# A change to a kernel

A Trainium2 kernel in raw Bass. Each change is traced through the code before it is run; then its result is given, and at the end why.

## The inputs

From the reference program:

~~~python
D_MODEL = 1024
BATCH = 1
SEQ = 1024
DEPTH = 1
HG_HEADS = 4
HG_DK = 128
HG_DV = 128
HG_WIDTH = HG_HEADS * HG_DK
HG_CHUNK = 64
DA_HEADS = 4
DA_HEAD = 64
DA_VDIM = 2 * DA_HEAD
DA_QK_WIDTH = DA_HEADS * 2 * DA_HEAD
DA_WIDTH = DA_HEADS * DA_VDIM
Q_BLOCK = 128
ROPE_THETA = 10000.0
N_GROUPS = 4
EXPERTS_PER_GROUP = 8
N_EXPERTS = N_GROUPS * EXPERTS_PER_GROUP
TOP_K = 2
D_FF_EXPERT = 512
MOE_BLOCK = 128
EPS = 1e-6
IN_COLS = 4 * HG_WIDTH + 2 * DA_QK_WIDTH + DA_WIDTH + 2 * D_MODEL
HEAD_DIM = 64
MIX_WIDTH = D_MODEL
A_HEADS = (MIX_WIDTH // 2) // HEAD_DIM
A_KV_HEADS = 2
A_GROUP = A_HEADS // A_KV_HEADS
B_HEADS = (MIX_WIDTH // 2) // HEAD_DIM
WINDOW = 128
BLOCK = 128
D_FF = 4 * D_MODEL
A_Q_W = A_HEADS * HEAD_DIM
A_KV_W = A_KV_HEADS * HEAD_DIM
B_W = B_HEADS * HEAD_DIM
IN_SPLITS = tuple(np.cumsum([A_Q_W, A_KV_W, A_KV_W, B_W, B_W, B_W]).tolist())
IN_WIDTH = A_Q_W + 2 * A_KV_W + 3 * B_W + B_HEADS
_drawn_inputs = setup_inputs
def setup_inputs(seed=0):
    out = dict(first_inputs(seed))
    for name, value in second_inputs(seed + 1).items():
        if name != "x":
            out[name + "_2"] = value
    return out
def setup_inputs(seed=0):
    import zlib
    import numpy as np
    out = dict(_drawn_inputs(seed))
    spreads = {}
    factors = {'hg_out_norm': 3.116,
     'b_router_group': 3.491,
     'attn_norm_g_2': 5.658,
     'q_norm_a_2': 8.0,
     'k_norm_a_2': 8.0,
     'sink_logits_2': 193.978,
     'q_norm_b_2': 8.0,
     'k_norm_b_2': 8.0,
     'mlp_norm_g_2': 3.506}
    for name, (base, spread) in spreads.items():
        noise = np.random.default_rng([zlib.crc32(name.encode()), seed]).standard_normal(out[name].shape)
        drawn = base * np.exp(spread * noise) if base else spread * noise
        out[name] = __import__('jax').numpy.asarray(drawn.astype(out[name].dtype))
    for name, factor in factors.items():
        out[name] = (out[name] * factor).astype(out[name].dtype)
    return out
~~~

## The kernel

This version passes the check below. Parts that the changes do not touch are left out, as marked.

~~~python
from contextlib import ExitStack
import math
import numpy as np
import concourse.bass as bass
import concourse.mybir as mybir
from concourse.alu_op_type import AluOpType as ALU
ACT = mybir.ActivationFunctionType
AX = mybir.AxisListType
F32, F32R, BF16, I32 = mybir.dt.float32, mybir.dt.float32r, mybir.dt.bfloat16, mybir.dt.int32
P = 128
S, D = 1024, 1024
NT, ND = S // P, D // P
N = 512
# ... lines 14 to 19 left out
NG, NE8, NE = 4, 8, 32
FF = 512
TOPK = 2
NBLK = (S * TOPK + NE * (P - 1)) // P
NBLK += NBLK % 2
NSLOT_BLK = NBLK + 2
NOWHERE = 4096
Y_LOW = 16
HD, AH, AKV, BH = 64, 8, 2, 8
# ... lines 29 to 31 left out
RING = 4
# ... lines 33 to 38 left out
    def then(ins):
        eng.wait_ge(sem, done(ins))
# ... lines 41 to 49 left out
        self.nc, self.base, self.n = nc, base, 0
    def at(self, name, kb, shape, dt=F32):
        self.n += 1
        return self.nc.alloc_sbuf_tensor_at(f"{name}_{self.n}", list(shape), dt, offset=self.base + (int(kb * KB) + 31) // 32 * 32)
RINGS, CONST, ACTS, FREE, XRES = 0, 24, 32, 96, 175
class Env:
    def __init__(self, nc, ctx, dram):
        self.nc, self.ctx, self.d, self.nsem = nc, ctx, dram, 0
        base = (nc.sbuf_base + 31) // 32 * 32
        ctx.enter_context(nc.sbuf_tensor("arena", [P, 207 * KB // 4], F32))
        self.mem = Mem(nc, base)
        self.pair = [ctx.enter_context(nc.psum_tensor(f"banks{i}", [P, 2 * N], F32)) for i in range(4)]
        self.bank = [self.pair[i // 2][:, i % 2 * N:i % 2 * N + N] for i in range(8)]
        at = self.mem.at
# ... lines 64 to 69 left out
        self.ident = at("ident", CONST, [P, P])
# ... lines 71 to 74 left out
    def sem(self, name):
        self.nsem += 1
        self.sems.append(self.nc.alloc_semaphore(name=f"{name}_{self.nsem}"))
        return self.sems[-1]
# ... lines 79 to 82 left out
def keep_clock(pe, v, bank, n):
    for _ in range(n):
        pe.matmul(v.bank[bank][:, 0:P], v.ident[:, :], v.ident[:, :], start=True, stop=True)
# ... lines 86 to 88 left out
class FirstColumns:
    BETWEEN = 3
    def __init__(self, v, w, cols, gain, raw_kb, hi_kb, lo_kb, gain_kb, small_kb, ready, free, link_name):
        at, sem = v.mem.at, v.sem
        self.v, self.w, self.gain, self.cols, self.ready, self.free = v, w, gain, cols, ready, free
        self.raw = [at(f"first_raw{i}", kb, [P, ND // 2, N]) for i, kb in enumerate(raw_kb)]
        self.hi, self.lo = at("first_hi", hi_kb, [P, ND, N], F32R), at("first_lo", lo_kb, [P, ND, N], F32R)
# ... lines 96 to 98 left out
        self.hi_done, self.lo_done = sem("first_hi_done"), sem("first_lo_done")
        self.rows_in = [sem(f"rows_in{t}") for t in range(NT)]
# ... lines 101 to 114 left out
    def low(self, dve, ks):
        for k in ks:
            dve.wait_ge(self.hi_done, k + 1)
            dve.tensor_tensor(self.lo[:, k, :], self.raw_of(k), self.hi[:, k, :].bitcast(F32), ALU.subtract).then_inc(self.lo_done, 1)
# ... lines 119 to 160 left out
    def multiply(self, pe, t):
        rows_ = slice(t * P, (t + 1) * P)
        hi, lo, out = self.v.act_hi, self.v.act_lo, self.v.bank[t % 2][:, :]
# ... lines 164 to 166 left out
        for k in range(ND):
            if t == 0:
                pe.wait_ge(self.lo_done, k + 1)
            pe.matmul(out, hi[:, k, rows_], self.hi[:, k, :], start=(k == 0), stop=False)
            pe.matmul(out, hi[:, k, rows_], self.lo[:, k, :], start=False, stop=False)
            mm = pe.matmul(out, lo[:, k, rows_], self.hi[:, k, :], start=False, stop=(k == ND - 1))
            if k == (self.BETWEEN if t else self.BETWEEN_FIRST) and t + 1 < NT:
# ... lines 174 to 186 stand in the diff
        self.copy = copy
        self.junk = v.mem.at("junk", FREE + 64, [P, D])
    def xs(self, t):
        return self.v.xres[:, t, :]
    def sync(self, sp):
        def rows_(t):
            sp.dma_start(self.v.xres[:, t, :], self.v.d["x"][t * P:(t + 1) * P, :]).then_inc(self.rows_in[t], 16)
# ... lines 194 to 221 left out
    def vector(self, dve):
        _, then = chain(dve, self.link)
# ... lines 224 to 228 left out
        for t in range(1, NT):
            if t + 1 < NT:
                self.norm(dve, then, t + 1, self.xs(t + 1))
            self.act_low(dve, t)
# ... lines 233 to 239 stand in the diff
                         v.sem("bank_ready"), v.sem("bank_free"), "block2_link")
        at = v.mem.at
# ... lines 242 to 259 stand in the diff
            act.wait_ge(self.squared, t)
# ... lines 261 to 263 left out
    def scalar(self, act):
# ... lines 265 to 267 left out
        for t in range(NT):
# ... lines 269 to 272 left out
            if t:
# ... lines 274 to 286 stand in the diff
            ins.then_inc(self.added, 1)
# ... lines 288 to 297 left out
    def __init__(self, kind, parts, cols, act, k, first, last, b0=0, rows_=(0, NT)):
        self.rows_ = rows_
        self.kind, self.parts, self.cols, self.act, self.k = kind, parts, cols, act, k
        self.first, self.last, self.b0 = first, last, b0
        self.after = None
        self.units = range(*rows_) if kind == "nat" else range(2 * (cols // P))
class Ring:
    def __init__(self, v, cols=N):
        self.v, self.cols = v, cols
        self.landed = [v.sem(f"w_landed{i}") for i in range(RING)]
        self.hi_done, self.lo_done = v.sem("w_hi_done"), v.sem("w_lo_done")
# ... lines 309 to 325 left out
class LastColumns:
    BETWEEN = 5
    def __init__(self, v, w, gain, act, raw_kb, hi_kb, lo_kb, gain_kb, junk_kb, xs_kb, start, free, freed, xs=4, junk_dt=F32):
        at, sem = v.mem.at, v.sem
# ... lines 330 to 332 left out
        self.hi, self.lo = at("last_hi", hi_kb, [P, ND, N], F32R), at("last_lo", lo_kb, [P, ND, N], F32R)
# ... lines 334 to 338 left out
        self.hi_done, self.lo_done = sem("last_hi_done"), sem("last_lo_done")
        self.out_done, self.added, self.squared = sem("last_out"), sem("last_added"), sem("last_squared")
        self.ms_done, self.rt_done, self.xs_done, self.turned = sem("ms_done"), sem("rt_done"), sem("xs_done"), sem("turned")
    def load(self, sp):
        for s, count in self.start:
# ... lines 344 to 352 left out
    def low(self, pool):
        for k in range(ND):
            pool.wait_ge(self.hi_done, k + 1)
            pool.tensor_tensor(self.lo[:, k, :], self.raw[:, k, :], self.hi[:, k, :].bitcast(F32), ALU.subtract).then_inc(self.lo_done, 1)
    def multiply(self, pe, t, between=None):
        hi, lo = self.act
# ... lines 359 to 449 left out
    nc, sem = v.nc, v.sem
    started = RING if ring else 0
    ring = ring or Ring(v)
    landed, hi_done, lo_done, used = ring.landed, ring.hi_done, ring.lo_done, sem("w_used")
# ... lines 454 to 459 left out
        def _(sp):
            def load(sp, i):
                if i >= RING:
                    sp.wait_ge(lo_done, i - RING + 1)
                for ap, c0, c1 in turns[i][0].parts:
                    sp.dma_start(v.w_raw[:, i % RING, c0:c1], ap).then_inc(landed[i % RING], 16)
            if head:
                head.sync(sp)
            if prelude:
                prelude.sync(sp)
            if sp_before:
                sp_before(sp)
            for i, (tile, units, n) in enumerate(turns):
                if i >= started:
                    load(sp, i)
                for f in sp_steps.get(n, ()):
                    f(sp)
            if tail:
                tail.sync(sp)
        count, arrived, spent, n_used, n_banks = [0] * RING, [], [], 0, NT if head else 0
# ... lines 480 to 509 left out
        def _(pool):
            def low(pool, i):
                cols = turns[i][0].cols
                pool.wait_ge(hi_done, i + 1)
                pool.tensor_tensor(v.w_lo[:, i % RING, :cols], v.w_raw[:, i % RING, :cols],
                                   v.w_hi[:, i % RING, :cols].bitcast(F32), ALU.subtract).then_inc(lo_done, 1)
            if head:
                head.gpsimd(pool)
            for i, (tile, units, n) in enumerate(turns):
                if i >= started:
                    low(pool, i)
                for f in pool_steps.get(n, ()):
                    pool.wait_ge(lo_done, n + 1)
                    f(pool)
            if pool_after:
                pool_after(pool)
            if tail:
                tail.gpsimd(pool)
        @block.vector
        def _(dve):
            if head:
                head.vector(dve)
            if prelude:
                prelude.vector(dve)
            dve_program(dve)
            if tail:
                tail.vector(dve)
# ... lines 537 to 587 left out
        at, sem = v.mem.at, v.sem
# ... lines 589 to 623 left out
    half = HD // 2
# ... lines 625 to 639 left out
    at = v.mem.at
# ... lines 641 to 652 left out
        at, sem = v.mem.at, v.sem
# ... lines 654 to 658 left out
        self.hi = [at(f"gate_hi{i}", RINGS + 8 + 4 * i, [P, ND, P], F32R) for i in range(2)]
        self.lo = [at(f"gate_lo{i}", RINGS + 16 + 4 * i, [P, ND, P], F32R) for i in range(2)]
        self.staged = at("gate_staged", CONST + 2, [P, 2, N])
        self.landed = [sem(f"gate_w_landed{i}") for i in range(2)]
        self.hi_done, self.lo_done = sem("gate_hi_done"), sem("gate_lo_done")
        self.ready, self.read = sem("gate_ready"), sem("gate_read")
# ... lines 665 to 689 left out
    def low(self, pool, b):
        pool.wait_ge(self.hi_done, b + 1)
        pool.tensor_tensor(self.lo_of(b), self.raw_of(b), self.hi_of(b).bitcast(F32), ALU.subtract).then_inc(self.lo_done, 1)
# ... lines 693 to 717 left out
        b, half = divmod(n, 2)
# ... lines 719 to 721 left out
    nc, at, sem, d = v.nc, v.mem.at, v.sem, v.d
# ... lines 723 to 728 left out
    index = {name: g for g, name in enumerate(order)}
# ... lines 730 to 756 left out
        for half in range(2):
# ... lines 758 to 796 left out
        done, then = chain(dve, link)
# ... lines 798 to 803 left out
        def norm(name, heads, gain, before, meanwhile=None):
# ... lines 805 to 841 left out
        at, sem = v.mem.at, v.sem
# ... lines 843 to 908 left out
    nc, at, sem, d = v.nc, v.mem.at, v.sem, v.d
# ... lines 910 to 924 left out
    v.hg_kept, v.rows_in = sem("hg_kept"), sem("qk_rows_in")
# ... lines 926 to 934 left out
        def _(sp):
            gates.load(sp, 1)
            for b in range(HG_BLOCKS):
                gates.load(sp, b + 2)
                if b == HG_BLOCKS - 2:
                    sp.dma_start(v.dq_rows[:, :], d["dq"][0:P, :]).then_inc(v.rows_in, 16)
                    sp.dma_start(v.dk_rows[:, :], d["dk"][0:P, :]).then_inc(v.rows_in, 16)
                for n in (2 * b, 2 * b + 1):
                    gates.store(sp, n)
# ... lines 944 to 1003 left out
        def _(pool):
            pool.memset(scT[:, :, :, :], 0.0).then_inc(zero, 1)
            gates.low(pool, 1)
            for h in range(HG_H):
                gates.low(pool, h + 2)
                pool.wait_ge(ops, 4 * h + 2)
                pool.dma_start(by_tile(v.hqT[:, h, :]), d["hog"][:, h * HG_D:(h + 1) * HG_D].rearrange("(t p) c -> p t c", p=P)).then_inc(hog_in[h], 16)
            gates.low(pool, 6)
            gates.low(pool, 7)
            gates.low(pool, 8)
            for h in range(HG_H):
                pool.wait_ge(normed, h + 1)
                pool.dma_start(d["o_hg"][:, h * HG_D:(h + 1) * HG_D].rearrange("(t p) c -> p t c", p=P), head(v.hv, h)).then_inc(v.hg_kept, 16)
# ... lines 1017 to 1152 left out
        mm = pe.matmul(pair[:, c], q_both, k_both[:, c], start=False, stop=(c.stop < nk))
    return pe.matmul(pair[:, nk - P:nk], v.ident_bf[:, :], v.mask_bf[:, :], start=False, stop=True)
def diff_attention_stage(v):
    nc, at, sem, d = v.nc, v.mem.at, v.sem, v.d
# ... lines 1157 to 1184 left out
    scored, maxed, exped, mixed = sem("scored"), sem("maxed"), sem("exped"), sem("mixed")
# ... lines 1186 to 1324 left out
        def _(pool):
            for i in range(2):
                for a in range(2):
                    pool.memset(q_lo[i][half_rows(1 - a), a, :, :].bitcast(F32), 0.0).then_inc(q_zero, 1)
                    pool.wait_ge(q_zero, 2 * i + a + 1)
            for b in range(HG_BLOCKS + 1, GATE_BLOCKS):
                gates.low(pool, b)
            ring.low_first(pool)
# ... lines 1333 to 1489 left out
def turn_rows(v, chunk, order=None, load=None, gains=None, scale=None):
    nc, sem = v.nc, v.sem
    order = order or [(t, h) for t in range(NT) for h in range(2)]
    turned, hi_done, lo_done = sem("turned"), sem("hi_done"), sem("lo_done")
    rows_in = [sem(f"turn_rows_in{t}") for t in range(NT)] if load else None
# ... lines 1495 to 1509 left out
    def vector(dve):
# ... lines 1511 to 1513 left out
        for n in range(2 * NT):
# ... lines 1515 to 1517 left out
            hi = part(v.act_hi, n).bitcast(F32)
# ... lines 1519 to 1524 left out
    def tensor(pe):
        for n in range(2 * NT):
            t, h = order[n]
            if n >= 8:
                pe.wait_ge(lo_done, n - 7)
            if load and h == 0:
                pe.wait_ge(rows_in[t], 16)
            if scale and h == 1:
                pe.wait_ge(scaled, t + 1)
            for c in range(4):
                mm = pe.transpose(v.bank[n % 8][:, c * P:(c + 1) * P], chunk(t, 4 * h + c), v.ident[:, :])
            mm.then_inc(turned, 1)
# ... lines 1537 to 1542 left out
def branch_stage(v):
    nc, at, sem, d = v.nc, v.mem.at, v.sem, v.d
# ... lines 1545 to 1587 left out
        done, then = chain(dve, link)
# ... lines 1589 to 1611 left out
    lo_done = sem("mix_lo_done")
# ... lines 1613 to 1618 left out
    def low(dve, i):
        g, u = i // 4, i % 4
        dve.wait_ge(hi_done, i + 1)
        c, t = 2 * g + u % 2, slice(u // 2 * N, u // 2 * N + N)
        dve.tensor_tensor(v.mix_lo[:, c, t], m[:, i % 2, :], v.mix_hi[:, c, t].bitcast(F32), ALU.subtract).then_inc(lo_done, 1)
# ... lines 1624 to 1664 left out
def router_rows(v, last):
    at, sem, d = v.mem.at, v.sem, v.d
    XS = last.XS
    xT = at("xT", RINGS, [P, 2, ND, P])
# ... lines 1669 to 1675 stand in the diff
    v.table_in = sem("table_in")
    xT_done, logit, link = sem("xT_done"), sem("logit"), sem("dve_link")
    LOGITS, ALL = 6, NG + NE
    def sync(sp):
        last.load(sp)
        sp.dma_start(wr[:, :, 0:NG], d["w_router_group"].rearrange("(k p) n -> p k n", p=P)).then_inc(const_in, 16)
        sp.dma_start(wr[:, :, NG:], d["w_router_expert"].rearrange("(k p) n -> p k n", p=P)).then_inc(const_in, 16)
        sp.dma_start(bias[:, 0:NG], d["b_router_group"].broadcast_to([P, NG])).then_inc(const_in, 16)
        sp.dma_start(bias[:, NG:], d["b_router_expert"].broadcast_to([P, NE])).then_inc(const_in, 16)
        sp.dma_start(v.upper[:, :], d["upper"]).then_inc(v.table_in, 16)
        sp.dma_start(v.firsts[:, :], d["firsts"].broadcast_to([P, N_FIRST])).then_inc(v.table_in, 16)
        sp.dma_start(v.y_rows[:, :, :], d["y_rows"].rearrange("p (a n) -> p a n", a=2)).then_inc(v.table_in, 16)
        sp.wait_ge(last.lo_done, ND)
# ... lines 1689 to 1713 left out
        _, then = chain(dve, link)
# ... lines 1715 to 1726 left out
    def tensor(pe):
        def logits(t):
            pe.wait_ge(xT_done, 2 * t + 2)
            if t == 0:
                pe.wait_ge(const_in, 64)
                pe.wait_ge(last.free, last.freed + LOGITS + 1)
            for k in range(ND):
                mm = pe.matmul(v.bank[LOGITS][:, t * ALL:(t + 1) * ALL], xT[:, t % 2, k, :], wr[:, k, :], start=(k == 0), stop=(k == ND - 1))
            mm.then_inc(logit, 1)
        for t in range(NT):
            last.multiply(pe, t, (lambda: last.turn(pe, t - 1, xT_done)) if t else None)
            if t:
                logits(t - 1)
        keep_clock(pe, v, 7, 2)
        last.turn(pe, NT - 1, xT_done)
        keep_clock(pe, v, 7, 5)
# ... lines 1743 to 1749 stand in the diff
    v.w_landed = [sem(f"w_landed{r}") for r in range(EXPERT_TILES)]
    v.xg = [at(f"xg{i}", RINGS + 4 * i, [P, D]) for i in range(2)]
# ... lines 1752 to 1755 left out
    v.idx_set, v.idx_seen = sem("idx_set"), sem("idx_seen")
    v.g_exp, v.p_exp = at("g_exp", CONST + 4, [P, NT * NG]), at("p_exp", CONST + 4.25, [P, NT])
# ... lines 1758 to 1763 stand in the diff
    pool.sem_inc(v.idx_seen, 1)
def gather_rows(v, pool, p):
    pool.indirect_dma_start(v.xg[p][:, :], None, v.d["xn"], bass.IndirectOffsetOnAxis(ap=v.idx[p][:, 0:1], axis=0),
                            bounds_check=S - 1, oob_is_err=False).then_inc(v.x_in[p], 16)
def expert_high(v, act, c):
    act.wait_ge(v.w_landed[c], 16)
    act.activation(v.e_hi[c % EXPERT_SLOTS][:, :], v.w_raw_e[c][:, :], ACT.Copy).then_inc(v.e_hi_done, 1)
def scatter_rows(v, pool, rows_, p):
    pool.indirect_dma_start(v.d["y"], bass.IndirectOffsetOnAxis(ap=v.idx[2 + p][:, 1:2], axis=0), rows_, None,
                            bounds_check=TOPK * S - 1, oob_is_err=False).then_inc(v.y_out[p], 16)
def load_expert_tile(v, sp, e, c, kind):
    r, half = c % EXPERT_TILES, c % 2
    src = v.d[kind][bass.ds(e, 1), :, :].rearrange("o (p k) n -> p (o k n)", p=P)
    sp.dma_start(v.w_raw_e[r][:, :], src[:, half * EXPERT_COLS:(half + 1) * EXPERT_COLS]).then_inc(v.w_landed[r], 16)
def router_stage(v):
    nc, at, sem, d = v.nc, v.mem.at, v.sem, v.d
    f = FREE
    lg, firsts, upper, y_rows = v.lg, v.firsts, v.upper, v.y_rows
    ones = at("ones", f + 28.5, [P, P])
    hot_row = at("hot_row", f + 48, [P, TOPK * NT, P], BF16)
    hot_blk = at("hot_blk", f + 60, [P, TOPK * NT, NBLK])
    hot_y = at("hot_y", f + 64, [P, TOPK * NT, 2, NBLK], BF16)
# ... lines 1786 to 1792 stand in the diff
    B = [at(f"small{i}", f + 43 + 0.25 * i, [P, NT * NE8]) for i in range(12)]
    cmp_ = at("cmp", f + 67.5, [P, NE * (NT - 1)])
# ... lines 1795 to 1798 left out
    v.e_w = at("e_w", CONST + 2, [P, TOPK, NT])
    v.blk_e = at("blk_e", CONST + 2.5, [1, NSLOT_BLK], I32)
    v.turns = at("turns", CONST + 2.75, [1, 8], I32)
    v.slots = at("slots", CONST + 3, [P, NBLK, 2], I32)
    link = sem("dve_link")
    x_exp, exped, chosen, ranked, ones_set = sem("x_exp"), sem("exped"), sem("chosen"), sem("ranked"), sem("ones_set")
    hot_made, slotted, slots_set = sem("hot_made"), sem("slotted"), sem("slots_set")
    def first(a, n):
        return firsts[:, a:a + n]
    widths = (NG, NE8, NSLOT_BLK, NT, NBLK // 2, P, NBLK, NE, NE)
# ... lines 1809 to 1816 stand in the diff
            pool.wait_ge(v.xg_set, 4)
            for p in range(2):
                scatter_rows(v, pool, v.xg[p][:, :], p)
            for p in range(2):
                pool.wait_ge(v.y_out[p], 16)
            pool.wait_ge(slots_set, 2)
            for p in range(2):
                set_index(v, pool, p, v.slots[:, p, :], 1 + p)
                gather_rows(v, pool, p)
        @block.scalar
        def _(act):
            act.activation(v.g_sum[:, 0:1], v.ident[:, 0:1], ACT.Exp)
            expert_high(v, act, 0)
            act.wait_ge(x_exp, 1)
            act.activation(v.g_exp[:, :], B[0][:, 0:NT * NG], ACT.Exp).then_inc(exped, 1)
            act.wait_ge(x_exp, 2)
            act.activation(v.p_exp[:, :], B[10][:, 0:NT], ACT.Exp).then_inc(exped, 1)
            expert_high(v, act, 1)
        @block.vector
        def _(dve):
# ... lines 1837 to 1866 left out
            for k in range(TOPK):
                ins = dve.tensor_tensor(picks[:, k, :].rearrange(four, t=NT, g=NG), hot[k].unsqueeze(2).broadcast_to([P, NT, NG, NE8]), of_group, ALU.mult)
                (done if k < TOPK - 1 else then)(ins)
# ... lines 1870 to 1875 stand in the diff
            c3 = cmp_[:, :].rearrange("p (e n) -> p e n", n=NT - 1)
            then(dve.tensor_tensor(c3, count.unsqueeze(2).broadcast_to([P, NE, NT - 1]), f_tile[:, 1:].unsqueeze(1).broadcast_to([P, NE, NT - 1]),
# ... lines 1878 to 1895 left out
            every = [P, TOPK * NT, NBLK]
# ... lines 1897 to 1901 left out
            for i in range(TOPK):
                a = slice(i * NT, (i + 1) * NT)
                dve.tensor_tensor(hot_row[:, a, :], f_row.unsqueeze(1).broadcast_to(part), row_f[:, a].unsqueeze(2).broadcast_to(part),
                                  ALU.is_equal).then_inc(hot_made, 1)
            y_row, past = A[0][:, 0:NBLK], A[3][:, 0:NBLK]
# ... lines 1907 to 1910 left out
            dve.tensor_copy(v.slots[:, :, 1], y_row).then_inc(slots_set, 1)
            dve.tensor_tensor(v.slots[:, :, 0], y_row, past, ALU.add).then_inc(slots_set, 1)
            n_more = NSLOT_BLK - NE
            c3 = cmp_blk[:, :].rearrange("p (b e) -> p b e", e=NE)
            then(dve.tensor_tensor(c3, upto[0:1].unsqueeze(1).broadcast_to([1, n_more, NE]),
                                   f_block[0:1, 0:n_more].unsqueeze(2).broadcast_to([1, n_more, NE]), ALU.is_le))
            then(dve.tensor_reduce(A[7][0:1, 0:n_more], c3, AX.X, ALU.add))
# ... lines 1918 to 1926 stand in the diff
            pe.wait_ge(ones_set, 2)
            keep_clock(pe, v, 7, 26)
# ... lines 1929 to 1945 left out
def experts_stage(v):
    nc, at, sem, d = v.nc, v.mem.at, v.sem, v.d
    TILES, SLOTS, COLS = EXPERT_TILES, EXPERT_SLOTS, EXPERT_COLS
    KD, KF = D // P, FF // P
    first_sem = len(v.sems)
    head = v.block2_head = FirstOfBlock2(v)
# ... lines 1952 to 1954 left out
    hi = v.e_hi
    lo = [at(f"w_lo{s}", o + 8 * (SLOTS + s), [P, COLS], F32R) for s in range(SLOTS)]
    o += 16 * SLOTS
    hid = at("hid", o, [P, FF])
# ... lines 1959 to 1964 stand in the diff
    idx = v.idx
    b_x, b_h1, b_h3, b_hT, b_y = v.bank[0:2], v.bank[2], v.bank[3], v.bank[4], v.bank[6:8]
    landed = v.w_landed
    hi_done, lo_done, w_used = v.e_hi_done, sem("w_lo_done"), sem("w_used")
    x_in, y_out = v.x_in, v.y_out
    x_turned, x_hi, x_lo = (sem(n) for n in ("x_turned", "x_hi", "x_lo"))
    silu_done, hid_done, h_turned, hidT_hi, hidT_lo, y_read = (sem(n) for n in ("silu_done", "hid_done", "h_turned", "hidT_hi", "hidT_lo", "y_read"))
    y_seen, link = sem("y_seen"), sem("dve_link")
    PAIR = 2 * TILES
    def loops(eng):
        return eng.value_load(v.turns[0:1, 0:1], min_val=NE // 2 - 1, max_val=NBLK // 2 - 1)
    with nc.Block(no_gpsimd_drain=True) as block:
        @block.sync
        def _(sp):
            n_loops = loops(sp)
# ... lines 1980 to 1983 left out
            def block_loads(i, p, more):
# ... lines 1985 to 1990 left out
                for c in (8, 9):
                    sp.wait_ge(lo_done, PAIR * i + 6 * p + c - TILES + 1)
                    load(e, c, "w3")
                if more:
                    e = expert(bass.ds(b + 2, 1))
                    for c in (10, 11):
                        sp.wait_ge(lo_done, PAIR * i + 6 * p + c - TILES + 1)
# ... lines 1998 to 2001 left out
            block_loads(n_loops, 0, False)
            e = expert(bass.ds(2 * n_loops + 1, 1))
# ... lines 2004 to 2013 stand in the diff
            def index(j, slots, count):
                set_index(v, pool, j, slots, count)
            def gather(p):
# ... lines 2017 to 2022 stand in the diff
                    pool.wait_ge(x_turned, 2 * b + 2)
                    pool.wait_ge(x_in[p], 16 * i + 16)
# ... lines 2025 to 2043 stand in the diff
            def high(i, c):
                if c >= 5:
                    act.wait_ge(w_used, PAIR * i + c - SLOTS + 1)
                act.wait_ge(landed[c % TILES], 32 * i + 16 * (c // TILES) + 16)
                act.activation(hi[c % SLOTS][:, :], raw[c % TILES][:, :], ACT.Copy).then_inc(hi_done, 1)
            def x_high(p, count):
                for h in range(2):
                    act.wait_ge(x_turned, count + h + 1)
                    act.activation(xT[p][0][:, 4 * h:4 * h + 4, :], b_x[h].rearrange("p (k t) -> p k t", t=P), ACT.Copy).then_inc(x_hi, 1)
            def gate(n_used):
                act.wait_ge(w_used, n_used)
# ... lines 2055 to 2058 left out
            def y_copy(p, i, n_used):
                act.wait_ge(w_used, n_used)
                act.wait_ge(y_out[p], 16 * i + 16)
                for h in range(2):
                    act.activation(y[p][:, h * N:(h + 1) * N], b_y[h][:, :], ACT.Copy).then_inc(y_read, 1)
# ... lines 2064 to 2079 left out
            act.wait_ge(w_used, 1)
            act.wait_ge(landed[4], 16)
            act.activation(hi[0][:, :], raw[4][:, :], ACT.Copy).then_inc(hi_done, 1)
# ... lines 2083 to 2089 left out
            plain_block(n_loops, 0, False)
            high(n_loops, 11)
# ... lines 2092 to 2098 stand in the diff
            def low(i, c):
                dve.wait_ge(hi_done, PAIR * i + c + 1)
                dve.tensor_tensor(lo[c % SLOTS][:, :], raw[c % TILES][:, :], hi[c % SLOTS][:, :].bitcast(F32), ALU.subtract).then_inc(lo_done, 1)
            def x_low(p, count):
                for h in range(2):
                    dve.wait_ge(x_hi, count + h + 1)
                    dve.tensor_tensor(xT[p][1][:, 4 * h:4 * h + 4, :], b_x[h].rearrange("p (k t) -> p k t", t=P),
                                      xT[p][0][:, 4 * h:4 * h + 4, :].bitcast(F32), ALU.subtract).then_inc(x_lo, 1)
            def times(b, n_used):
                dve.wait_ge(w_used, n_used)
# ... lines 2109 to 2126 left out
            dve.sem_inc(hid_done, 1)
            dve.sem_inc(y_read, 2)
            low(0, 0)
            n_loops = loops(dve)
            x_low(0, 0)
# ... lines 2132 to 2153 stand in the diff
                pe.matmul(out, left[0], right[0], start=first, stop=False)
                pe.matmul(out, left[0], right[1], start=False, stop=False)
                return pe.matmul(out, left[1], right[0], start=False, stop=last)
# ... lines 2157 to 2162 left out
            def up(i, c, p, bank):
                half = c % 2
                pe.wait_ge(lo_done, PAIR * i + c + 1)
                for k in range(KD // 2):
                    cols, kk = slice(k * N, (k + 1) * N), half * KD // 2 + k
                    mm = three(bank[:, :], [x[:, kk, :] for x in xT[p]], [w[c % SLOTS][:, cols] for w in (hi, lo)], kk == 0, kk == KD - 1)
                mm.then_inc(w_used, 1)
# ... lines 2170 to 2175 left out
            def down(i, c):
                half = c % 2
                pe.wait_ge(lo_done, PAIR * i + c + 1)
                for k in range(KF // 2):
                    for h in range(D // N):
# ... lines 2181 to 2186 stand in the diff
                    pe.wait_ge(x_in[1 - p], 16 * i + 16 + 16 * p)
                    turn_x(1 - p)
# ... lines 2189 to 2201 left out
            n_loops = loops(pe)
# ... lines 2203 to 2217 left out
            turn_h(b)
            keep_clock(pe, v, 5, 9)
# ... lines 2220 to 2227 stand in the diff
def block2_tensors(v):
    at = v.mem.at
# ... lines 2230 to 2236 left out
    v.upto, v.ones_b = at("upto", o, [P, P]), at("ones_b", o + 0.5, [P, P])
# ... lines 2238 to 2243 left out
class AttentionOperands:
    SEQUENCE = [(0, 2), (0, 0), (0, 1), (1, 0), (1, 1), (1, 2)] + [(t, step) for t in range(2, NT) for step in range(3)]
    OF_ACT, OF_DVE = (2, 2, AKV + 1), (2, 2, 0)
    TOP, BOTTOM = slice(0, HD), slice(HD, 2 * HD)
    def __init__(self, v):
        at, sem = v.mem.at, v.sem
# ... lines 2250 to 2270 left out
        for b, bank in enumerate(banks):
# ... lines 2272 to 2292 left out
    def dve_part(self, dve, t, step, banks):
        for b, bank in enumerate(banks if step < 2 else ()):
            heads = slice(4 * b, 4 * b + 4)
            dve.wait_ge(self.prep_act, self.act_upto[t, step] - 1 + b)
            if step == 0:
                lo, hi = self.q_both[t % 2][self.BOTTOM, heads, :], self.q_hi[t % 2][self.TOP, heads, :]
            else:
                lo, hi = self.k_both[self.TOP, heads, self.tile(t)], self.k_hi[self.TOP, heads, self.tile(t)]
# ... lines 2301 to 2323 left out
    def columns(self, dve, done, then):
# ... lines 2325 to 2329 left out
        hi = c_hi[:, :, :].bitcast(F32)
# ... lines 2331 to 2340 left out
def project2_stage(v):
    nc, at, sem, d = v.nc, v.mem.at, v.sem, v.d
# ... lines 2343 to 2345 left out
    index = {name: g for g, name in enumerate(order)}
# ... lines 2347 to 2366 left out
    head = v.block2_head
# ... lines 2368 to 2444 left out
    head.copy = keep_qa
    def dve_program(dve):
        done, then = chain(dve, link)
# ... lines 2448 to 2465 left out
        then(dve.scalar_tensor_tensor(out=dif[:, :, :], in0=u[:, :, :], scalar=-1.0, in1=e[:, :, :], op0=ALU.add, op1=ALU.subtract))
# ... lines 2467 to 2533 left out
    nc, at, sem, d = v.nc, v.mem.at, v.sem, v.d
# ... lines 2535 to 2564 left out
        before = min(7, starts[t] - starts[t - 1])
# ... lines 2566 to 2569 left out
    scored, maxed, exped = sem("scored"), sem("maxed"), sem("exped")
# ... lines 2571 to 2576 left out
        def _(sp):
            sp.dma_start(alibi[1][:, :, :], d["alibi"][:, HALF:2 * HALF, :]).then_inc(alibi_in, 16)
# ... lines 2579 to 2609 left out
        def _(pool):
            for t in range(2, NT):
                pool.wait_ge(scored, starts[t - 1])
                for step in range(2):
                    ops.pool_part(pool, t, step)
# ... lines 2615 to 2751 left out
    sem, d = v.sem, v.d
# ... lines 2753 to 2769 left out
class Rounds:
    A, B, C = ("11", "S1", "S2", "S4", "S3", "12", "22"), ("11", "T1", "T2", "22", "T3", "21", "T4"), ("11", "22", "12", "12", "22", "11", "21")
    SUMMED_APART = (0, 1, 2, 4)
    PARTS, RING, PRODUCTS = 14, 3, 7
# ... lines 2774 to 2777 left out
        at, sem, d = v.mem.at, v.sem, v.d
# ... lines 2779 to 2790 left out
        self.copied, self.summed, self.joined = sem("copied"), sem("summed"), sem("joined")
        self.rectified, self.squared = sem("rectified"), sem("squared")
        self.slots = [{"11": 0, "12": 1, "22": 2, "21": 3}]
# ... lines 2794 to 2881 left out
        r, p, _ = self.of(q)
# ... lines 2883 to 2944 left out
    sem = v.sem
    made = sem("xT_made")
# ... lines 2947 to 2978 left out
        _, then = chain(dve, sem("dve_link"))
# ... lines 2980 to 2989 left out
    def tensor(pe):
        for t in range(NT):
            last.multiply(pe, t)
            if t:
                last.turn(pe, t - 1, made)
        w.first_part(pe, last.added)
        last.turn(pe, NT - 1, made)
# ... lines 2997 to 3004 left out
        at = 2 * p + 4 - (w.up(r) and p >= 5)
# ... lines 3006 to 3204 left out
    loaded, made = v.sem("constants"), v.sem("constants_bf")
    with nc.Block() as block:
        @block.sync
        def _(sp):
            sp.dma_start(v.ident[:, :], d["ident"]).then_inc(loaded, 16)
            sp.dma_start(v.mask_f[:, :], d["mask"]).then_inc(loaded, 16)
        @block.vector
        def _(dve):
            dve.wait_ge(loaded, 32)
            dve.tensor_copy(v.ident_bf[:, :], v.ident[:, :]).then_inc(made, 1)
            dve.tensor_copy(v.mask_bf[:, :], v.mask_f[:, :]).then_inc(made, 1)
# ... lines 3216 to 3239 left out
    half = DA_D // 2
# ... lines 3241 to 3249 left out
    y_row = (token[:, None, :] + S * np.arange(TOPK)[None, :, None]).reshape(P, TOPK * NT) - NOWHERE
# ... lines 3251 to 3287 left out
~~~

## The check

Each version is built for the chip and then run in the instruction-level simulator with its race detector on. The run must end, and the outputs must be finite and agree with the reference within bounds. A version can fail by a data race, a semaphore race, a deadlock, NaN or inf, wrong values, a read of memory that it has not written, or a refusal by the build. The simulator fills memory that was never written with NaN and refuses most reads of bytes that still belong to an earlier tile. The race detector takes semaphore waits and drains, with what follows from them, as order. Queue order serves between TensorE's matmuls and transposes, except in the row-tile case below; on another engine it does not order a compute instruction's write after an earlier compute instruction's read, whatever the distance. It also counts as data races, when nothing orders them, two engines on one PSUM bank and 32-partition quadrant, reads included; two matmuls from different row tiles of one tiling mode into one bank and quadrant; and two Pool instructions in which different Q7 cores both read or both write the same 16 partitions, the cores being counted from each operand's start partition. A wait on an engine's compute instruction covers its earlier compute instructions. Most reads of SBUF or PSUM bytes last written under another tensor's name are refused, padding included.

## Change 1, to the kernel above

~~~diff
--- before.py
+++ after.py
@@ -174,13 +174,13 @@
                 self.turn(pe, t + 1)
         mm.then_inc(self.ready, 1)
     def tensor(self, pe):
-        keep_clock(pe, self.v, 7, self.SPARE[0])
+        keep_clock(pe, self.v, self.JUNK, self.SPARE[0])
         self.turn(pe, 0)
-        keep_clock(pe, self.v, 7, self.SPARE[1])
+        keep_clock(pe, self.v, self.JUNK, self.SPARE[1])
         for t in range(NT):
             self.multiply(pe, t)
 class FirstOfInput(FirstColumns):
-    SPARE = (20, 10)
+    SPARE, JUNK = (20, 10), 7
     BETWEEN_FIRST = ND - 1
     def __init__(self, v, ready, free, copy):
         super().__init__(v, v.d["w_in"], COL["dq"], v.d["norm_mix"], (FREE, FREE + 8), FREE + 16, FREE + 32, FREE + 72, CONST + 7, ready, free, "input_link")
@@ -233,7 +233,7 @@
             self.take(dve, t - 1)
         self.take(dve, NT - 1)
 class FirstOfBlock2(FirstColumns):
-    SPARE = (38, 10)
+    SPARE, JUNK, SUMMED = (16, 10), 1, 2
     XS, SLOTS, BETWEEN_FIRST = 3, 3, FirstColumns.BETWEEN
     def __init__(self, v):
         super().__init__(v, v.d["w_in_2"], COL2["qa"], v.d["attn_norm_g_2"], (RINGS, FREE + 64), FREE + 16, FREE + 32, FREE + 72, CONST + 5.5,
@@ -242,18 +242,69 @@
         self.xs_ = at("xs", FREE + 48, [P, self.XS, D])
         self.y = [at(f"y_rows{i}", kb, [P, TOPK, D]) for i, kb in enumerate((RINGS + 8, RINGS + 16, FREE + 64))]
         self.added, self.second_in = v.sem("added"), v.sem("second_row_in")
+        self.share = at("share", FREE + 56, [P, self.SUMMED, TOPK, P])
+        self.picked, self.shareT = at("picked", FREE + 58, [P, 2 * self.SUMMED, P]), at("shareT", FREE + 76, [P, self.SUMMED, P])
+        self.made, self.share_turned, self.share_kept = v.sem("shares_made"), v.sem("share_turned"), v.sem("share_kept")
+        self.half_down, self.y_kept, self.summed, self.last_out = v.sem("half_down"), v.sem("y_kept"), v.sem("rows_summed"), v.sem("last_out")
+        self.slots_free, self.others_out = v.sem("slots_free"), v.sem("others_out")
     def xs(self, t):
         return self.xs_[:, t % self.XS, :]
+    def make_shares(self, dve, then):
+        v, f_row = self.v, self.v.firsts[:, ROW_AT:ROW_AT + P]
+        every = range(self.SUMMED)
+        for t in every:
+            for k in range(TOPK):
+                a = k * NT + t
+                ins = dve.scalar_tensor_tensor(out=self.picked[:, 2 * k + t, :], in0=f_row, scalar=v.row_f[:, a:a + 1],
+                                               in1=v.e_last[:, k, t:t + 1].broadcast_to([P, P]), op0=ALU.is_equal, op1=ALU.mult)
+        then(ins)
+        dve.tensor_tensor(self.picked[:, 0:2, :], self.picked[:, 0:2, :], self.picked[:, 2:4, :], ALU.add).then_inc(self.made, 1)
+        for t in every:
+            for k in range(TOPK):
+                ins = dve.tensor_scalar(self.share[:, t, k, :], v.ident[:, :], v.e_w[:, k, t:t + 1], None, ALU.mult)
+        ins.then_inc(self.made, 1)
+    def turn_shares(self, pe):
+        pe.wait_ge(self.made, 1)
+        for t in range(self.SUMMED):
+            mm = pe.transpose(self.v.bank[5][:, t * P:(t + 1) * P], self.picked[:, t, :], self.v.ident[:, :])
+        mm.then_inc(self.share_turned, 1)
+    def keep_shares(self, act):
+        act.wait_ge(self.share_turned, 1)
+        act.activation(self.shareT[:, :, :], self.v.bank[5][:, 0:2 * P].rearrange("p (a t) -> p a t", t=P), ACT.Copy).then_inc(self.share_kept, 1)
+    def sum_rows(self, pe, t):
+        if t == 0:
+            pe.wait_ge(self.made, 2)
+            pe.wait_ge(self.share_kept, 1)
+            pe.wait_ge(self.second_in, 16)
+        pe.wait_ge(self.rows_in[t], 16)
+        for k in range(TOPK):
+            for h in range(2):
+                pe.matmul(self.v.bank[4 + 2 * t + h][:, :], self.share[:, t, k, :], self.y_row(t, k)[:, h * N:(h + 1) * N], start=(k == 0), stop=False)
+    def sum_last(self, pe, t):
+        for h in range(2):
+            mm = pe.matmul(self.v.bank[4 + 2 * t + h][:, :], self.shareT[:, t, :], self.y_last[:, h * N:(h + 1) * N], start=False, stop=True)
+        mm.then_inc(self.summed, 1)
+    def tensor(self, pe):
+        pe.wait_ge(self.y_kept, 2)
+        self.sum_last(pe, 0)
+        self.sum_rows(pe, 1)
+        self.sum_last(pe, 1)
+        super().tensor(pe)
+    def load_rows(self, sp, t):
+        rows_of = self.v.d["y"].rearrange("(k t p) c -> t p k c", p=P, t=NT)
+        if t == 0:
+            for k in range(TOPK):
+                sp.dma_start(self.y_row(0, k), rows_of[0, :, k, :]).then_inc((self.rows_in[0], self.second_in)[k], 16)
+        else:
+            sp.dma_start(self.y[t % self.SLOTS][:, :, :], rows_of[t, :, 0:TOPK, :]).then_inc(self.rows_in[t], 16)
     def y_row(self, t, k):
         return self.y[t % self.SLOTS][:, k, :]
     def sync(self, sp):
-        rows_of = self.v.d["y"].rearrange("(k t p) c -> t p k c", p=P, t=NT)
-        for k in range(TOPK):
-            sp.dma_start(self.y_row(0, k), rows_of[0, :, k, :]).then_inc((self.rows_in[0], self.second_in)[k], 16)
-        for t in range(1, NT):
+        sp.wait_ge(self.last_out, 16)
+        for t in range(self.SUMMED, NT):
             if t >= self.SLOTS:
                 sp.wait_ge(self.added, t - self.SLOTS + 1)
-            sp.dma_start(self.y[t % self.SLOTS][:, :, :], rows_of[t, :, 0:TOPK, :]).then_inc(self.rows_in[t], 16)
+            self.load_rows(sp, t)
     def square(self, act, t):
         act.wait_ge(self.added, t + 1)
         if t:
@@ -274,13 +325,27 @@
                 self.take(act, t - 1)
         self.take(act, NT - 1)
     def gpsimd(self, pool):
-        pass
+        pool.wait_ge(self.y_kept, 2)
+        pool.wait_ge(self.second_in, 16)
+        for t in range(self.SUMMED):
+            pool.wait_ge(self.rows_in[t], 16)
+        pool.indirect_dma_start(self.v.d["y"], bass.IndirectOffsetOnAxis(ap=self.v.idx[3][:, 1:2], axis=0), self.y_last[:, :], None,
+                                bounds_check=TOPK * S - 1, oob_is_err=False).then_inc(self.last_out, 16)
     def vector(self, dve):
         _, then = chain(dve, self.link)
         def add(t):
             x = self.v.xres[:, t, :]
+            if t < self.SUMMED:
+                dve.wait_ge(self.summed, t + 1)
+                for h in range(2):
+                    c = slice(h * N, h * N + N)
+                    ins = dve.tensor_tensor(x[:, c], self.v.bank[4 + 2 * t + h][:, :], x[:, c], ALU.add)
+                    if h == 0:
+                        then(ins)
+                ins.then_inc(self.added, 1)
+                return
             for k in range(TOPK):
-                dve.wait_ge(self.second_in if t == 0 and k else self.rows_in[t], 16)
+                dve.wait_ge(self.rows_in[t], 16)
                 ins = dve.scalar_tensor_tensor(out=x, in0=self.y_row(t, k), scalar=self.v.e_w[:, k, t:t + 1], in1=x, op0=ALU.mult, op1=ALU.add)
                 if k == 0:
                     then(ins)
@@ -1669,7 +1734,7 @@
     wr = at("w_router", FREE + 72, [P, ND, NG + NE])
     bias = at("b_router", FREE + 73.25, [P, NG + NE])
     lg = v.lg = at("logits", FREE + 73.5, [P, NT, NG + NE])
-    v.firsts = at("firsts", FREE + 74.75, [P, N_FIRST])
+    v.firsts = at("firsts", FREE + 77.5, [P, N_FIRST])
     v.upper, v.y_rows = at("upper", FREE + 76.25, [P, P]), at("y_rows", FREE + 76.75, [P, 2, TOPK * NT])
     expert_memory(v)
     const_in, stored = sem("const_in"), [sem(f"xn_stored{i}") for i in range(XS)]
@@ -1743,7 +1808,8 @@
         logits(NT - 1)
     return Tail(sync, scalar, gpsimd, vector, tensor)
 EXPERT_TILES, EXPERT_COLS, EXPERT_SLOTS = 6, 4 * N, 4
-N_FIRST = NG + NE8 + NSLOT_BLK + NT + NBLK // 2 + P + NBLK + 2 * NE
+ROW_AT = NG + NE8 + NSLOT_BLK + NT + NBLK // 2
+N_FIRST = ROW_AT + P + NBLK + 2 * NE
 def expert_memory(v):
     at, sem = v.mem.at, v.sem
     v.w_raw_e = [at(f"w_raw{r}", ACTS + 8 * r, [P, EXPERT_COLS]) for r in range(EXPERT_TILES)]
@@ -1758,6 +1824,8 @@
     v.g_sum, v.p_sum = at("g_sum", CONST + 4.5, [P, NT]), at("p_sum", CONST + 4.75, [P, NT])
     v.idx = [at(f"idx{i}", CONST + 6 + 0.125 * i, [P, 2], I32) for i in range(4)]
     v.y_out = [sem(f"y_out{i}") for i in range(2)]
+    v.nil, v.nil_set, v.y_cleared = at("nil", FREE + 68.5, [P, D]), sem("nil_set"), sem("y_cleared")
+    v.e_last = at("e_last", CONST + 2.25, [P, TOPK, NT])
 def set_index(v, pool, j, slots, count):
     pool.tensor_copy(v.idx[j][:, :], slots).then_inc(v.idx_set, 1)
     pool.wait_ge(v.idx_set, count)
@@ -1786,7 +1854,7 @@
     dest = at("dest", f + 29.125, [P, TOPK * NT])
     dest_i = at("dest_i", f + 29.25, [P, TOPK * NT], I32)
     row_i = at("row_i", f + 29.375, [P, TOPK * NT], I32)
-    row_f = at("row_f", f + 29.5, [P, TOPK * NT])
+    row_f = v.row_f = at("row_f", CONST + 2.125, [P, TOPK * NT])
     base = at("base", f + 29.625, [P, TOPK * NT])
     ss, ms, rt, tmp = (at(f"r{i}", f + 30 + 0.125 * i, [P, NT]) for i in range(4))
     A = [at(f"route{i}", f + 31 + i, [P, NT * NE]) for i in range(12)]
@@ -1809,8 +1877,16 @@
     f_group, f_expert, f_block, f_tile, f_turn, f_row, f_base, f_own, f_more = (
         first(a, n) for a, n in zip(np.cumsum((0,) + widths[:-1]).tolist(), widths))
     with nc.Block(no_gpsimd_drain=True) as block:
+        @block.sync
+        def _(sp):
+            sp.wait_ge(v.nil_set, 1)
+            for k in range(TOPK):
+                for t in range(FirstOfBlock2.SUMMED):
+                    a = k * S + t * P
+                    sp.dma_start(d["y"][a:a + P, :], v.nil[:, :]).then_inc(v.y_cleared, 16)
         @block.gpsimd
         def _(pool):
+            pool.memset(v.nil[:, :], 0.0).then_inc(v.nil_set, 1)
             for p in range(2):
                 pool.memset(v.xg[p][:, :], 0.0).then_inc(v.xg_set, 1)
                 pool.memset(v.idx[2 + p][:, :], NOWHERE).then_inc(v.xg_set, 1)
@@ -1870,6 +1946,13 @@
             dve.tensor_tensor(taken[:, :], picks[:, 0, :], picks[:, 1, :], ALU.add).then_inc(chosen, 1)
             dve.tensor_tensor(grid(B[0], NG), G, g_top.unsqueeze(2).broadcast_to([P, NT, NG]), ALU.subtract).then_inc(x_exp, 1)
             dve.tensor_tensor(B[10][:, 0:NT], ms[:, :], ss[:, :], ALU.subtract).then_inc(x_exp, 1)
+            dve.wait_ge(exped, 2)
+            then(dve.tensor_reduce(v.g_sum[:, :], v.g_exp[:, :].rearrange("p (t n) -> p t n", n=NG), AX.X, ALU.add))
+            then(dve.reciprocal(v.g_sum[:, :], v.g_sum[:, :]))
+            then(dve.tensor_scalar(v.p_sum[:, :], v.p_exp[:, :], 1.0, None, ALU.add))
+            then(dve.reciprocal(v.p_sum[:, :], v.p_sum[:, :]))
+            then(dve.tensor_tensor(v.e_w[:, 0, :], v.p_sum[:, :], v.g_sum[:, :], ALU.mult))
+            then(dve.tensor_tensor(v.e_w[:, 1, :], v.e_w[:, 0, :], v.p_exp[:, :], ALU.mult))
             dve.wait_ge(ranked, 1)
             count, more, upto = A[4][:, 0:NE], A[5][:, 0:NE], A[6][:, 0:NE]
             then(dve.tensor_copy(count, v.bank[1][:, 0:NE]))
@@ -1918,9 +2001,13 @@
             then(dve.tensor_copy(v.blk_e[:, 0:NE], f_block[0:1, 0:NE]))
             then(dve.tensor_scalar(v.blk_e[:, NE:], A[7][0:1, 0:n_more], float(NE - 1), None, ALU.min))
             n_pairs = (NBLK - NE) // 2
-            then(dve.tensor_scalar(A[8][0:1, 0:n_pairs], f_turn[0:1, 0:n_pairs], upto[0:1, NE - 1:NE], None, ALU.is_lt))
-            then(dve.tensor_reduce(A[9][0:1, 0:1], A[8][0:1, 0:n_pairs], AX.X, ALU.add))
+            then(dve.tensor_scalar(A[8][:, 0:n_pairs], f_turn[:, 0:n_pairs], upto[:, NE - 1:NE], None, ALU.is_lt))
+            then(dve.tensor_reduce(A[9][:, 0:1], A[8][:, 0:n_pairs], AX.X, ALU.add))
             then(dve.tensor_scalar(v.turns[:, 0:1], A[9][0:1, 0:1], float(NE // 2 - 1), None, ALU.add))
+            last_base = A[9][:, 1:2]
+            then(dve.tensor_scalar(last_base, A[9][:, 0:1], float(2 * P), float(P * (NE - 1)), ALU.mult, ALU.add))
+            then(dve.scalar_tensor_tensor(out=v.e_last[:, :, :], in0=base[:, :].rearrange("p (k t) -> p k t", t=NT), scalar=last_base,
+                                          in1=v.e_w[:, :, :], op0=ALU.is_equal, op1=ALU.mult))
         @block.tensor
         def _(pe):
             pe.wait_ge(v.table_in, 48)
@@ -1959,6 +2046,7 @@
     silu = at("silu", o + 2, [P, FF])
     hidT = [at(f"hidT{i}", o + 4 + 2 * i, [P, KF, P], F32R) for i in range(2)]
     y = [at(f"y{i}", o + 8 + 4 * i, [P, D]) for i in range(2)]
+    head.y_last = y[1]
     xg = v.xg
     xT = [[at(f"xT{i}{j}", RINGS + 8 + 8 * i + 4 * j, [P, KD, P], F32R) for j in range(2)] for i in range(2)]
     warm = at("warm", CONST + 5.75, [P, 8])
@@ -2004,10 +2092,15 @@
             for c in (10, 11):
                 sp.wait_ge(lo_done, PAIR * n_loops + c - TILES + 1)
                 load(e, c, "w2")
+            sp.wait_ge(v.y_cleared, 32 * FirstOfBlock2.SUMMED)
             head.load_half(sp, 1)
             head.load_gain(sp)
             sp.wait_ge(x_turned, 4 * n_loops + 4)
             head.load_half(sp, 0)
+            sp.wait_ge(head.slots_free, 1)
+            sp.wait_ge(head.others_out, 1)
+            head.load_rows(sp, 0)
+            head.load_rows(sp, 1)
         @block.gpsimd
         def _(pool):
             n_loops = loops(pool)
@@ -2017,6 +2110,10 @@
                 gather_rows(v, pool, p)
             def scatter(p):
                 scatter_rows(v, pool, y[p][:, :], p)
+            def row_index(i, p, count):
+                pool.wait_ge(y_out[p], 16 * i + 16)
+                pool.sem_inc(y_seen, 1)
+                index(2 + p, v.slots[:, bass.ds(2 * i + p, 1), :].rearrange("p o c -> p (o c)"), count)
             def block_rows(i, p, more, count):
                 b = 2 * i + p
                 if more:
@@ -2025,19 +2122,18 @@
                     index(p, v.slots[:, bass.ds(b + 2, 1), :].rearrange("p o c -> p (o c)"), count)
                     gather(p)
                     count = count + 1
-                pool.wait_ge(y_out[p], 16 * i + 16)
-                pool.sem_inc(y_seen, 1)
-                index(2 + p, v.slots[:, bass.ds(b, 1), :].rearrange("p o c -> p (o c)"), count)
+                row_index(i, p, count)
                 pool.wait_ge(y_read, 2 * b + 4)
                 pool.sem_inc(y_seen, 1)
                 scatter(p)
+            pool.wait_ge(v.y_cleared, 32 * FirstOfBlock2.SUMMED)
             with pool.Fori(0, n_loops) as i:
                 for p in range(2):
                     block_rows(i, p, True, 4 * i + 2 * p + 3)
-            for p in range(2):
-                block_rows(n_loops, p, False, 4 * n_loops + p + 3)
-            for p in range(2):
-                pool.wait_ge(y_out[p], 16 * n_loops + 32)
+            block_rows(n_loops, 0, False, 4 * n_loops + 3)
+            row_index(n_loops, 1, 4 * n_loops + 4)
+            pool.wait_ge(y_out[0], 16 * n_loops + 32)
+            pool.sem_inc(head.others_out, 1)
         @block.scalar
         def _(act):
             n_loops = loops(act)
@@ -2092,7 +2188,11 @@
             h_high(2 * n_loops + 1)
             act.wait_ge(w_used, PAIR * n_loops + 10)
             head.high(act, range(ND))
-            y_copy(1, n_loops, PAIR * n_loops + 12)
+            head.keep_shares(act)
+            act.wait_ge(y_out[1], 16 * n_loops + 16)
+            for h in range(2):
+                act.wait_ge(*((head.half_down, 1) if h == 0 else (w_used, PAIR * n_loops + 12)))
+                act.activation(head.y_last[:, h * N:(h + 1) * N], b_y[h][:, :], ACT.Copy).then_inc(head.y_kept, 1)
         @block.vector
         def _(dve):
             _, then = chain(dve, link)
@@ -2132,22 +2232,21 @@
             for c in range(1, 5):
                 low(0, c)
             x_low(1, 2)
-            then(dve.tensor_reduce(v.g_sum[:, :], v.g_exp[:, :].rearrange("p (t n) -> p t n", n=NG), AX.X, ALU.add))
-            then(dve.reciprocal(v.g_sum[:, :], v.g_sum[:, :]))
-            then(dve.tensor_scalar(v.p_sum[:, :], v.p_exp[:, :], 1.0, None, ALU.add))
-            then(dve.reciprocal(v.p_sum[:, :], v.p_sum[:, :]))
-            then(dve.tensor_tensor(v.e_w[:, 0, :], v.p_sum[:, :], v.g_sum[:, :], ALU.mult))
-            then(dve.tensor_tensor(v.e_w[:, 1, :], v.e_w[:, 0, :], v.p_exp[:, :], ALU.mult))
             with dve.Fori(0, n_loops) as i:
                 for p in range(2):
                     plain_block(i, p, True)
             plain_block(n_loops, 0, False)
             b = 2 * n_loops + 1
             times(b, PAIR * n_loops + 10)
+            dve.sem_inc(head.slots_free, 1)
             low(n_loops, 11)
             h_low(b)
+            dve.wait_ge(y_out[0], 16 * n_loops + 32)
+            head.make_shares(dve, then)
+            dve.wait_ge(w_used, PAIR * n_loops + 11)
+            head.low(dve, range(ND // 2))
             dve.wait_ge(w_used, PAIR * n_loops + 12)
-            head.low(dve, range(ND))
+            head.low(dve, range(ND // 2, ND))
         @block.tensor
         def _(pe):
             def three(out, left, right, first, last):
@@ -2181,6 +2280,14 @@
                         cols, kk = slice(k * D + h * N, k * D + (h + 1) * N), half * KF // 2 + k
                         mm = three(b_y[h][:, :], [x[:, kk, :] for x in hidT], [w[c % SLOTS][:, cols] for w in (hi, lo)], kk == 0, kk == KF - 1)
                 mm.then_inc(w_used, 1)
+            def down_by_halves(i, c):
+                half = c % 2
+                pe.wait_ge(lo_done, PAIR * i + c + 1)
+                for h in range(D // N):
+                    for k in range(KF // 2):
+                        cols, kk = slice(k * D + h * N, k * D + (h + 1) * N), half * KF // 2 + k
+                        mm = three(b_y[h][:, :], [x[:, kk, :] for x in hidT], [w[c % SLOTS][:, cols] for w in (hi, lo)], kk == 0, kk == KF - 1)
+                    mm.then_inc(w_used if h else head.half_down, 1)
             def plain_block(i, p, turn):
                 b, c = 2 * i + p, 6 * p
                 if turn:
@@ -2220,8 +2327,9 @@
             pe.wait_ge(hidT_lo, b + 1)
             pe.wait_ge(y_read, 2 * b + 2)
             down(n_loops, 10)
-            down(n_loops, 11)
-            keep_clock(pe, v, 5, 18)
+            head.turn_shares(pe)
+            down_by_halves(n_loops, 11)
+            head.sum_rows(pe, 0)
 QA_W, KVA_W, B_W = AH * HD, 2 * AKV * HD, BH * HD
 COL2 = dict(zip(("qa", "kva", "qb", "kb", "vb", "f"), np.cumsum([0, QA_W, KVA_W, B_W, B_W, B_W]).tolist()))
 KVF_W = KVA_W + BH
~~~

### Trace

**Step 1. Hunks in order.**
- `FirstColumns.tensor`: warm-up bank becomes `self.JUNK`; 7 for `FirstOfInput`, 1 for `FirstOfBlock2`, whose `SPARE` is now (16, 10) and `SUMMED` 2.
- `FirstOfBlock2`: buffers `share`, `picked`, `shareT`; nine semaphores; helpers on banks 4 to 7; loads of tiles 0 and 1 leave `sync`.
- `gpsimd`: last scatter from `y_last`. `vector`: tiles 0 and 1 are added from PSUM.
- `firsts` moves to FREE+77.5; `ROW_AT`, `nil`, `nil_set`, `y_cleared`, `e_last` are new; `row_f` moves to CONST+2.125.
- Router: zero memset and four clearing DMAs; `e_w` computed earlier; `A[8]`, `A[9]` on all partitions; `e_last`.
- Experts: waits on `y_cleared`, `slots_free`, `others_out`; the last block splits off; `down_by_halves`, `turn_shares`, `sum_rows(0)`.

**Step 2. Placement.** `NBLK` = 6112 // 128 = 47, then 48; `NSLOT_BLK` = 50. `N_FIRST` = 4+8+50+8+24+128+48+64 = 334 words, 1336 bytes. `firsts` spans FREE+77.5 to 78.81, below `XRES` at FREE+79. `y_rows` ends at 76.88, so they are apart. `ROW_AT` = 94 is the sum of the first five `widths`, hence `f_row`.
`nil` spans FREE+68.5 to 72.5. `cmp_` is 896 bytes and ends at 68.375. `wr` at 72 overlaps it, but `wr` is last read by the logits of the earlier stage. `cmp_blk` is allocated in omitted lines, so its distance from `nil` cannot be checked. In CONST, `e_w` ends at 2.0625, `row_f` covers 2.125 to 2.1875, `e_last` 2.25 to 2.3125, `blk_e` starts at 2.5.

**Step 3. Does clearing race with scatters?** The DMAs cover rows 0-255 and 1024-1279, in all 64 increments. Pool waits `y_cleared` for 32*2 = 64 before its first real scatter. The router's dummy scatters carry `NOWHERE` = 4096 against a bound of 2047, so they write no row. `sp` also waits 64 before `load_half(1)` at FREE+64..72 and the gain at 72, both of which lie over `nil`. The memset is followed by `nil_set`, which `sp` awaits.

**Step 4. Moved weights.** `dve.wait_ge(exped, 2)` follows both `x_exp` increments, and ACT needs only those and `w_landed[0]`. The ACT warm-up write to `g_sum` precedes `exped`. Each result is chained with `then`. `chosen` has already been given, so PE's wait for `chosen` is not held by this wait.

**Step 5. Is the last block named rightly?** With n extra pairs, `turns` = n+15 and the last block is 2(n+15)+1 = 2n+31. `last_base` = 256n + 128*31 = 128(2n+31). For n=0 that is 3968, block 31. An odd number of extra blocks leaves the last empty, and `e_last` becomes zero. `base` itself is computed in omitted lines. Operands on all partitions use `f_turn` and `upto`; the latter's source `A[4]` is copied from the bank on all partitions, as far as printed.

**Step 6. Pool counts.** Two indices are set before the loop and four per trip. Trip 0 uses 3,4 then 5,6; after n trips the value is 4n+2. The last pair uses 4n+3 and 4n+4, matching the code. `y_out` holds 16 after the dummies and 16n+16 after the loop; block 0 of the tail takes `y_out[0]` to 16n+32. `row_index(n_loops, 1, ...)` waited for `y_out[1]` at 16n+16, so `others_out` stands for every scatter except the last.

**Step 7. Row loads.** `y[0]`, `y[1]` of the head lie over `xT[0]`, `xT[1]`. DVE increments `slots_free` only after `w_used` reaches 12n+10, when tile 9, the last `up`, has finished. Hence no reader of `xT` remains. The rows of tiles 0 and 1 are zero or scattered, never unwritten, so a diagonal matmul meets no NaN from DRAM.

**Step 8. Shares over the old y[0].** The offset o is set in omitted lines; the overlay is consistent with `y[0]` at FREE+56..60 and `y[1]` at 60..64. DVE waits `y_out[0]` at 16n+32 before writing `share` and `picked`, which covers the DMA read and the ACT copy before it. `picked` indices 2k+t give 0,1 and 2,3, and the sum over k is right. `then(ins)` orders the in-place sum.
The transpose puts expert row on the partition; `shareT.T @ y_last` therefore gives tokens. Both operands are F32. `shareT` lies over dead `upper`.

**Step 9. Can the tail deadlock?** PE finishes tile 10, then waits `made` 1. DVE gets there after `low(n_loops, 11)`, `h_low` and the pool's scatter, which needs `y_read` 4n+4 from ACT's earlier `y_copy`. None needs `turn_shares`. DVE then waits `w_used` +11, given by tile 10 before the PE wait. ACT finishes `head.high`, keeps the shares, and reads the y banks. Every wait has an earlier source.
Low k 0..3 fills 8 KB over lo slot 2, tile 10's; +11 frees it. k 4..7 fills slot 3; +12 frees that.

**Step 10. PSUM.** In `down_by_halves`, tile 11 has kk 2,3; bank 6 stops at kk 3 and gives `half_down`. ACT reads bank 6 while PE writes bank 7, different banks. `sum_rows(0)` writes banks 4 and 5. Bank 4 was last read before `hidT_lo`, awaited before `down(…, 10)`; bank 5 waits `share_kept`. `sum_rows(1)` starts banks 6 and 7 after `y_kept` 2. The first matmul of each bank starts with start=True, so the bits are reset as the Trainium skill's PSUM page requires, and `sum_last` adds.
DVE waits `summed` before reading, with one PSUM and one SBUF input. `JUNK` = 1 keeps warm-up away from the sums. The banks of `turn` are omitted; tile 0's turn must avoid 6 and 7, which the printed lines do not show.

**Step 11. Late scatter.** Pool waits `y_kept`, `second_in` and `rows_in[0..1]`, so reads of tiles 0 and 1 precede the write. `sp` waits `last_out` before tile 2. `y_last` and `idx[3]` must survive into this block. `xs` covers 48..60 and raw starts at 64, leaving 60..64 alone; the output of `square` is omitted. xs slot 2 lies over `share`, but its first write follows `added` 3, hence both `summed` increments. Row slots 0 and 1 are refilled after `added` 1 and 2, likewise after PE's reads.

**Step 12. Weighing.** No printed line yields a fault. The riskiest new access is loading tiles 0 and 1 before the final scatter, closed by `others_out` and the pool's waits on `rows_in`. Remaining risk lies in omitted places: `cmp_blk`, the turn banks and the square's scratch. The forecast is a pass.

Verdict before the run: it passes the check (chance of passing: 73 in 100).

### Result

The version passed the check.

## Why change 1 passed

A near version read memory that it had not written, or went out of bounds:

~~~text
RuntimeError: Attempt to read data for sbuf tensor nil_141_6815 (id: 147) accessed memory that's potentially conflicting with
  - cmp_180_8936 (line 53, 
~~~

From that version to this one:

~~~diff
--- before.py
+++ after.py
@@ -1825,5 +1825,5 @@
     v.idx = [at(f"idx{i}", CONST + 6 + 0.125 * i, [P, 2], I32) for i in range(4)]
     v.y_out = [sem(f"y_out{i}") for i in range(2)]
-    v.nil, v.nil_set, v.y_cleared = at("nil", FREE + 68, [P, D]), sem("nil_set"), sem("y_cleared")
+    v.nil, v.nil_set, v.y_cleared = at("nil", FREE + 68.5, [P, D]), sem("nil_set"), sem("y_cleared")
     v.e_last = at("e_last", CONST + 2.25, [P, TOPK, NT])
 def set_index(v, pool, j, slots, count):
~~~

The place most easily broken is the new zero buffer `v.nil`, which must stay intact while four DMAs copy it into `y`. `cmp_ = at("cmp", f + 67.5, [P, NE * (NT - 1)])` takes 32 * 7 * 4 = 896 bytes per partition, FREE+67.5 to 68.375. Vector writes it in the same router block, and no printed wait holds that write until `y_cleared`.

The near version put `nil` at FREE+68, so it shared 384 bytes per partition with `cmp_`. Its message names exactly this pair: a read of `nil` "potentially conflicting with" `cmp`. The only differing line moves `nil` to FREE+68.5, which leaves 128 bytes between them. The rule, from the check and the message, is that most reads of SBUF or PSUM bytes last written under another tensor's name are refused.

At the other end `nil` reaches FREE+72.5, under `head.load_half(sp, 1)` and the gain. `sp.wait_ge(v.y_cleared, 32 * FirstOfBlock2.SUMMED)`, 64 for four DMAs of 16, stands before both loads. Pool waits for the same 64 before its first real scatter, so a zero cannot land over a result.

On a chip. No chip run of this version is shown, and a pass in the simulator leaves that open.

The trace in hindsight. Step 2 decided it: it set `nil` at 68.5 to 72.5 against a `cmp_` that ends at 68.375, the very gap the near version lacked; step 3 closed the upper end. Steps 2, 5, 8, 10 and 11 rested in part on left-out lines: the place of `cmp_blk`, the computing of `base`, the offset `o`, the banks of `turn`, the output of `square`. The pass settles that none of these fails under the checker. Step 12 ranked the loading of tiles 0 and 1 before the final scatter as riskiest and left the gap of 128 bytes unranked.

To carry over. When a change adds a buffer at a hand-set offset that DMAs read while another engine works, compute in bytes the end of each neighbour written in that window, and find the wait before every later tensor laid over it.
